# A change to a kernel

A Trainium2 kernel in raw Bass. Each change is traced through the code before it is run; then its result is given, and at the end why.

## The inputs

From the reference program:

~~~python
D_MODEL = 1024
BATCH = 1
SEQ = 512
DEPTH = 2
HEAD_DIM = 64
N_EVEN = (DEPTH + 1) // 2
N_ODD = DEPTH // 2
NORM_EPS = 1e-6
D_FF = ((8 * D_MODEL // 3 + 255) // 256) * 256
POOL_WINDOWS = (2, 4, 8, 16)
POOL_GROUPS = len(POOL_WINDOWS)
POOL_WIDTH = D_MODEL // 4
POOL_GC = POOL_WIDTH // POOL_GROUPS
ATTN_Q_HEADS = (3 * D_MODEL // 4) // HEAD_DIM
ATTN_KV_HEADS = ATTN_Q_HEADS // 3
GQA_GROUP = ATTN_Q_HEADS // ATTN_KV_HEADS
WINDOW = 128
ATTN_BLOCK = 128
ROPE_THETA = 10000.0
EVEN_IN = POOL_WIDTH + (ATTN_Q_HEADS + 2 * ATTN_KV_HEADS) * HEAD_DIM
EVEN_MIX = POOL_WIDTH + ATTN_Q_HEADS * HEAD_DIM
CONV_CH = D_MODEL // 2
CONV_K = 31
SSM_INNER = D_MODEL
SSM_HEAD_DIM = 64
SSM_HEADS = SSM_INNER // SSM_HEAD_DIM
SSM_GROUPS = 4
SSM_STATE = 128
SSM_CONV = 4
SSM_CHUNK = 128
SSM_XBC = SSM_INNER + 2 * SSM_GROUPS * SSM_STATE
ODD_IN = 2 * CONV_CH + SSM_INNER + SSM_XBC + 2 * SSM_HEADS
ODD_MIX = CONV_CH + SSM_INNER
GRID_W = 64
Q_BLOCK = 128
EPS = 1e-6
def setup_inputs(seed=0):
    out = dict(first_inputs(seed))
    for name, value in second_inputs(seed + 1).items():
        if name != "x":
            out[name + "_2"] = value
    return out
def setup_inputs(seed=0):
    import zlib
    import numpy as np
    out = dict(_drawn_inputs(seed))
    spreads = {}
    factors = {'ev_sink': 8.0,
     'cv_ln_b': 4.383,
     'ssm_conv_b': 2.782,
     'q_norm_g_2': 7.412,
     'k_norm_g_2': 7.501,
     'q_a_norm_g_2': 5.779}
    for name, (base, spread) in spreads.items():
        noise = np.random.default_rng([zlib.crc32(name.encode()), seed]).standard_normal(out[name].shape)
        drawn = base * np.exp(spread * noise) if base else spread * noise
        out[name] = jnp.asarray(drawn.astype(out[name].dtype))
    for name, factor in factors.items():
        out[name] = (out[name] * factor).astype(out[name].dtype)
    return out
~~~

## The kernel

This version passes the check below. Parts that the changes do not touch are left out, as marked.

~~~python
from contextlib import ExitStack
import concourse.bass as bass
import numpy as np
from concourse import mybir
P = 128
S = 512
D = 1024
KD = D // P
F = 2816
NF = F // P
EPS = 1e-6
RING = 6
# ... lines 13 to 18 left out
PIECE = 256
# ... lines 20 to 23 left out
ACCS = 5
STAT, SPREAD = 5, 6
TURNED, HEADS = 5, (4, 7)
BEHIND = 3
F2 = 4096
NH = F2 // 2 // P
HD = 64
# ... lines 31 to 39 left out
SH, SG, SN = 16, 4, 128
# ... lines 41 to 43 left out
QR, KR = 3, 2
RAWS = 5
# ... lines 46 to 53 left out
        self.tiles = 0
# ... lines 55 to 60 left out
        self.units = 0
        self.heads = 0
# ... lines 63 to 68 left out
        k.blocks, k.tiles, k.hidden, k.sums, k.squares = self.blocks, self.tiles, self.hidden, self.sums, self.squares
        k.norms, k.xr, k.xn, k.units, k.heads = self.norms, self.xr, self.xn, self.units, self.heads
# ... lines 71 to 84 left out
def build(nc, t, stop=99):
    with ExitStack() as ctx:
        def sb(name, shape, dt=F32):
            return ctx.enter_context(nc.sbuf_tensor(name, shape, dt))
        def sem(name):
            return ctx.enter_context(nc.semaphore(name))
        def over(under, *tensors):
            with ExitStack() as same:
                return [same.enter_context(nc.sbuf_tensor(name, shape, dt)) for name, shape, dt in tensors]
# ... lines 94 to 116 left out
        e_tab, e_wg, e_small, e_nsink, e_mask, e_ident, e_pw, e_u, e_a, e_qk, e_v, m_hi, m_lo = over(
# ... lines 118 to 130 left out
        y_lo, _, z_hi, g_hi = over("hh", *[(n + "_", s, d) for n, s, d in odd_fixed[:-2]], ("y_lo", [P, 2, SG, S], F32R),
# ... lines 132 to 139 left out
        b_tab, b_small, c_hi, c_lo, b_qk, b_va, b_rot, _, b_qn, b_qr, b_kn, b_kr, b_vb = over(
# ... lines 141 to 150 left out
        with ExitStack() as same:
            scores = [same.enter_context(nc.psum_tensor(f"scores{i}", [P, 2, S], F32)) for i in range(2)]
# ... lines 153 to 172 left out
        scores_ready, rowmax_ready, probs_ready = sem("scores_ready"), sem("rowmax_ready"), sem("probs_ready")
        sums_inverted, probs_scaled = sem("sums_inverted"), sem("probs_scaled")
        turned_a, turned_b, copied_a, copied_b = sem("turned_a"), sem("turned_b"), sem("copied_a"), sem("copied_b")
        attended, head_rounded, head_split = sem("attended"), sem("head_rounded"), sem("head_split")
# ... lines 177 to 200 left out
        def half(h):
# ... lines 202 to 214 left out
        def rest_block(pool, g):
            slot, width = g % RING, widths[g]
            pool.wait_ge(w_rounded, g + 1)
            for at in range(0, width, PIECE):
                part = slice(at, min(at + PIECE, width))
# ... lines 220 to 230 left out
        def sum_squares(pe, src, first, mean=0, to=STAT):
# ... lines 232 to 247 left out
        def post_sums_pe(pe, e, h):
            pe.wait_ge(sum_used, 2 + e.sums)
            pe.wait_ge(y_squared, e.at("ysq") - 1 + h)
            for n in (2 * h, 2 * h + 1):
                tok = slice(n * P, (n + 1) * P)
                pe.matmul(bank[STAT][:, n:n + 1], sqsum[:, tok], meancol[:, 0:1], start=n == 0, stop=False,
                          skip_group_check=True)
                mm = pe.matmul(bank[STAT][:, n:n + 1], sq[:, 1, tok], meancol[:, 0:1], start=False, stop=True,
                               skip_group_check=True)
# ... lines 257 to 296 left out
        def tail_square_act(act, c, e, h, y=None):
# ... lines 298 to 300 left out
            else:
                act.wait_ge(*((half_done, e.at("half")) if h == 0 else (blocks_done, block_done(e.blocks - 1))))
                src = bank[(e.tiles - 2 + h) % ACCS][:, 0:HALF]
            act.activation(sq[:, 1, half(h)], src, ACT.Square).then_inc(y_squared, 1)
        def tail_copy_dve(dve, e, h, y, added):
            src = bank[(e.tiles - 2 + h) % ACCS][:, 0:HALF]
            if added:
                dve.wait_ge(*((half_done, e.at("half")) if h == 0 else (blocks_done, block_done(e.blocks - 1))))
                dve.tensor_tensor(y[:, KD - 1, half(h)], y[:, KD - 1, half(h)], src, ALU.add).then_inc(acc_drained, 1)
            else:
                dve.wait_ge(y_squared, e.at("ysq") - 1 + h)
                dve.tensor_copy(y[:, KD - 1, half(h)], src).then_inc(acc_drained, 1)
        def grow_dve(dve, ch, e, gain, y, added, short, low):
# ... lines 314 to 326 left out
            for i in range(2 * KD):
                h, k = divmod(i, KD)
                dve.wait_ge(dve_step, at[i])
                dve.tensor_tensor(x[:, k, half(h)], x[:, k, half(h)], tmp[:, i // 2 % 2, half(i % 2)], ALU.add)\
# ... lines 331 to 342 left out
        def pre_dve(dve, ch, e, gain, prev):
# ... lines 344 to 346 left out
            def low(i):
                h, k = divmod(i, KD)
                dve.wait_ge(xh_ready, c.xn + i + 1)
                dve.scalar_tensor_tensor(out=xl[:, k, half(h)], in0=x[:, k, half(h)], scalar=gains[:, gain, k:k + 1],
                                         in1=xh[:, k, half(h)].bitcast(F32), op0=ALU.mult, op1=ALU.subtract)\
# ... lines 352 to 366 left out
        def pre_act(act, e, gain, first, y=None, short=False):
            c, L = e.copy(), e.blocks
            if not first:
# ... lines 370 to 374 left out
            for i in range(2 * KD):
                h, k = divmod(i, KD)
                if first:
# ... lines 378 to 380 left out
                act.activation(xh[:, k, half(h)], x[:, k, half(h)], ACT.Copy, scale=gains[:, gain, k:k + 1])\
                   .then_inc(xh_ready, 1)
                act.activation(work[:, k, half(h)], x[:, k, half(h)], ACT.Square).then_inc(x_squared, 1)
                if i == (1 if short else 3) and not first:
                    tail_square_act(act, c, e, 1, y)
                if i == (3 if short else 5) and not first:
# ... lines 387 to 389 left out
                if i == KD:
                    round_to(act, L + (FIRST if first else FIRST - 1))
# ... lines 392 to 395 left out
        def pre_pe(pe, e, first, opened):
            B, T = e.blocks, e.tiles
            c = e.copy()
            if not first:
# ... lines 400 to 403 left out
            def high(i, tiles):
                h, k = divmod(i, KD)
                for j in tiles:
                    out, slot = bank[(T + j) % ACCS][:, half(h)], (B + j) % RING
                    pe.matmul(out, w_hi[:, slot, k * P:(k + 1) * P], xh[:, k, half(h)], start=k == 0, stop=False)
                    pe.matmul(out, w_lo[:, slot, k * P:(k + 1) * P], xh[:, k, half(h)], start=False, stop=False)
            def low(i, tiles):
                h, k = divmod(i, KD)
                pe.wait_ge(xl_ready, c.xn + i + 1)
                for j in tiles:
                    out, slot = bank[(T + j) % ACCS][:, half(h)], (B + j) % RING
                    mm = pe.matmul(out, w_hi[:, slot, k * P:(k + 1) * P], xl[:, k, half(h)], start=False, stop=k == KD - 1)
                    if i == 2 * KD - 1:
                        mm.then_inc(blocks_done, 1)
            for i in range(2 * KD):
                if i == SUMS_B and not first:
                    post_sums_pe(pe, e, 1)
                if i == SPREAD_B and not first:
# ... lines 422 to 426 left out
            for j in range(opened, FIRST):
                pe.wait_ge(acc_drained, acc_free(T + j))
                pe.wait_ge(w_rest, B + j + 1)
                for k in range(KD):
# ... lines 431 to 435 left out
                    mm = three(pe, bank[(T + j) % ACCS][:], (B + j) % RING, k, xh[:, k, :], xl[:, k, :], k == 0, k == KD - 1)
# ... lines 437 to 439 left out
        def pre_end(c, first):
            if not first:
# ... lines 442 to 492 left out
        def y_dve(dve, c, m, blk):
            dve.wait_ge(blocks_done, block_done(blk))
            dve.tensor_copy(y[:, m, :], bank[(c.tiles + m) % ACCS][:]).then_inc(acc_drained, 1)
# ... lines 496 to 499 left out
        def out_end(c):
# ... lines 501 to 503 left out
            c.add("half", 1)
        def ffn_sp(sp, c, i):
# ... lines 506 to 509 left out
            for m in range(KD):
                for b, nk in enumerate(DOWN):
                    load(sp, g + 3 * m + b, t["ffn_down"][i, m][:, b * 1024:b * 1024 + nk * P])
        def ffn_pe(pe, c, e):
            B, T = c.blocks, c.tiles
            for j in range(FIRST, 2 * NF):
                pe.wait_ge(acc_drained, acc_free(T + j))
                pe.wait_ge(w_rest, B + j + 1)
                products(pe, bank[(T + j) % ACCS][:], (B + j) % RING, *xs_of(xh, xl, KD), True, True)
            k = c.copy()
            k.blocks, k.tiles = B + 2 * NF, T + 2 * NF
            down = [xs_of(hh, hl, nk, 8 * b) for b, nk in enumerate(DOWN)]
            for m in range(KD - 1):
                pe.wait_ge(acc_drained, acc_free(k.tiles))
                for b, nk in enumerate(DOWN):
                    if m == 0:
                        pe.wait_ge(hl_done, 2 + c.hidden + 8 * b + nk)
                    products(pe, bank[k.tiles % ACCS][:], take_block(pe, k), *down[b], b == 0, b == 2)
# ... lines 528 to 541 left out
        def ffn_dve(dve, ch, c):
            B, T, H = c.blocks, c.tiles, c.hidden
            for n in range(NF):
                dve.wait_ge(blocks_done, block_done(B + 2 * n))
                dve.wait_ge(hl_done, H + n + 1)
                dve.tensor_tensor(sig[:, n % 2, :], bank[(T + 2 * n) % ACCS][:], factor, ALU.mult)\
                   .then_inc(acc_drained, 1)
                dve.wait_ge(blocks_done, block_done(B + 2 * n + 1))
                dve.tensor_tensor(h[:, n % 2, :], bank[(T + 2 * n + 1) % ACCS][:], factor, ALU.mult)\
# ... lines 551 to 573 left out
        def xs_of(hi, lo, n, first=0):
            return [hi[:, first + k, :] for k in range(n)], [lo[:, first + k, :] for k in range(n)]
# ... lines 576 to 580 left out
        def project(pe, c, tile, parts):
            pe.wait_ge(acc_drained, acc_free(tile))
            for b, (hi, lo) in enumerate(parts):
                products(pe, bank[tile % ACCS][:], take_block(pe, c), hi, lo, b == 0, b == len(parts) - 1)
        def y_begin(dve, ch):
            ch.link(dve.memset(sqsum[:], 0.0))
        def out_pe(pe, c, e, parts, first=0):
            for m in range(first, KD - 1):
# ... lines 589 to 599 left out
        def out_dve(dve, ch, c, nblk, g0, y, first=0):
            if first == 0:
                y_begin(dve, ch)
            for m in range(first, KD - 1):
                dve.wait_ge(blocks_done, block_done(g0 + nblk * m + nblk - 1))
                dve.tensor_copy(y[:, m, :], bank[(c.tiles + m) % ACCS][:]).then_inc(acc_drained, 1)
                y_sum(dve, c, m)
        def attend_pe(pe, c, units, turned, fill):
            n = len(units)
            for s in range(n + BEHIND + 1):
                if s in fill:
                    pe.wait_ge(probs_ready, c.units + n)
                    pe.wait_ge(head_split, c.heads + n // 4 - 1)
                    fill[s]()
                if s < n:
# ... lines 615 to 630 stand in the diff
                    for side, (done, free) in enumerate(((turned_a, copied_a), (turned_b, copied_b))):
                        if g:
                            pe.wait_ge(free, g)
                        for j in range(u["keys"] // P):
# ... lines 635 to 646 stand in the diff
                        for side in range(2):
                            mm = pe.matmul(bank[HEADS[hd % 2]][side * HD:(side + 1) * HD, u["n"] * P:(u["n"] + 1) * P],
                                           u["v"][side][j], turned[g % 2][:, side, j * P:(j + 1) * P],
                                           start=j == 0, stop=j == many - 1, skip_group_check=True)
                    mm.then_inc(attended, 1)
        def attend_dve(dve, ch, c, units, turned):
            n = len(units)
            for s in range(n + BEHIND + 3):
                if s < n:
                    u, g = units[s], c.units + s
                    r = red[:, g % 4, :]
                    dve.wait_ge(scores_ready, g + 1)
                    if g >= 4:
                        dve.wait_ge(probs_scaled, g - 3)
                    ch.link(dve.reduce_max(r[:, 0:2], scores[g % 2][:, :, 0:u["keys"]], mybir.AxisListType.X))
# ... lines 662 to 670 left out
                if 0 <= s - 1 < n:
                    u, g = units[s - 1], c.units + s - 1
                    r = red[:, g % 4, :]
                    dve.wait_ge(probs_ready, g + 1)
                    if u["nsink"] is not None:
                        ch.link(dve.tensor_tensor(r[:, 4:6], r[:, 4:6], r[:, 6:8], ALU.add))
                    dve.reciprocal(r[:, 8:10], r[:, 4:6]).then_inc(sums_inverted, 1)
                if 0 <= s - BEHIND < n:
                    u, g = units[s - BEHIND], c.units + s - BEHIND
                    dve.wait_ge(turned_b, g + 1)
                    if g >= 2:
# ... lines 682 to 689 stand in the diff
        def attend_act(act, c, units, turned):
            n = len(units)
            for s in range(n + BEHIND + 2):
                if 0 <= s - BEHIND < n:
                    u, g = units[s - BEHIND], c.units + s - BEHIND
# ... lines 695 to 697 left out
                    act.activation(turned[g % 2][:, 0, 0:u["keys"]], bank[TURNED][:, 0:u["keys"]], ACT.Copy)\
                       .then_inc(copied_a, 1)
                if s < n:
# ... lines 701 to 706 left out
                        act.activation(r[:, 6:8], r[:, 6:8], ACT.Exp)
                    for side in range(2):
                        scale = u["scale"] if u["col"] is None else stat[:, 0, u["col"] + side:u["col"] + side + 1]
                        ins = act.activation(pbuf[:, g % 4, side, 0:u["keys"]], scores[g % 2][:, side, 0:u["keys"]], ACT.Exp,
                                             bias=r[:, 2 + side:3 + side], scale=scale,
# ... lines 712 to 719 stand in the diff
            for s, u in enumerate(units):
                g = c.units + s
                pool.wait_ge(sums_inverted, g + 1)
                p = pbuf[:, g % 4, :, 0:u["keys"]]
                pool.tensor_tensor(p, p, red[:, g % 4, 8:10].unsqueeze(2).broadcast_to([P, 2, u["keys"]]), ALU.mult)\
                    .then_inc(probs_scaled, 1)
        def attend_end(c, units):
            c.units += len(units)
            c.heads += len(units) // 4
        NB = S // P
        def even_units():
            units = []
            for j, pair in enumerate(EVEN_PAIRS):
                keys = pair[0] // 3 // 2
                for n in range(NB):
# ... lines 735 to 742 stand in the diff
                        hi=m_hi[:, 2 + j, :], lo=m_lo[:, 2 + j, :]))
            return units
        even_turned = [tmp, e_u[:, :, 0:S]]
        e_vt = work[:, 0:2, :]
        def even_sp(sp, c):
# ... lines 748 to 763 left out
        def even_pe(pe, c, e):
            k = Counts()
            k.blocks = c.blocks + FIRST
            for n, (kind, i) in list(enumerate(EVEN_ORDER))[FIRST:]:
                tile = c.tiles + n
                out = bank[tile % ACCS][:]
# ... lines 770 to 790 left out
            B, T = c.blocks + 12, c.tiles + len(EVEN_ORDER)
            def columns_of(ks):
                for q in ks:
                    for m in range(OPEN):
                        mm = three(pe, bank[(T + m) % ACCS][:], (B + m) % RING, q, m_hi[:, q, :], m_lo[:, q, :],
                                   q == 0, q == KD - 1)
                        if q == KD - 1:
                            mm.then_inc(blocks_done, 1)
            def pooled_part():
                pe.wait_ge(pool_split, 2)
                pe.wait_ge(w_rest, B + OPEN)
                columns_of((0,))
            attend_pe(pe, c, units, even_turned, {len(units) + BEHIND - 1: pooled_part, len(units) + BEHIND: lambda: columns_of((1,))})
            pe.wait_ge(head_split, c.heads + len(units) // 4 - 1)
            columns_of(range(2, KD - 1))
            pe.wait_ge(head_split, c.heads + len(units) // 4)
            columns_of((KD - 1,))
            k.blocks, k.tiles = B + OPEN, T + OPEN
            out_pe(pe, k, e, [xs_of(m_hi, m_lo, KD)], OPEN)
        def even_act(act, c):
            g = c.blocks
            for n, (kind, i) in enumerate(EVEN_ORDER):
# ... lines 813 to 816 left out
                if kind == "lin" and i >= 2:
                    act.wait_ge(blocks_done, block_done(g - 1))
                    act.activation(raw[:, i % 4, :], bank[(c.tiles + n) % ACCS][:], ACT.Copy).then_inc(raw_copied, 1)
# ... lines 820 to 826 left out
        def even_dve(dve, ch, c):
# ... lines 828 to 837 left out
            def pools(i):
# ... lines 839 to 842 left out
                rows = slice(HD, P) if i == 0 else slice(0, P)
                ch.link(dve.tensor_tensor(b[rows, 2:W - 1], a[rows, 1:W - 2], a[rows, 3:W], ALU.add))
# ... lines 845 to 850 left out
            for n, (kind, i) in enumerate(EVEN_ORDER):
                src = bank[(c.tiles + n) % ACCS][:]
# ... lines 853 to 859 left out
                elif kind == "lin":
                    dve.wait_ge(raw_copied, c.at("raw") + i - 1)
                    dve.tensor_tensor(e_qk[:, i - 2, :], src, e_tab[:, 0:S], ALU.mult).then_inc(acc_drained, 1)
                    if i in (5, 7):
                        pools((i - 5) // 2)
                elif kind == "rot":
# ... lines 866 to 871 left out
                    dve.tensor_tensor(e_qk[:, i - 2, :], e_qk[:, i - 2, :], tmp[:, i % 2, :], ALU.add)\
                       .then_inc(rotated, 1)
                elif kind == "grp":
                    side += 1
                    dve.wait_ge(side_done, side)
                    dve.wait_ge(rotated, sum(k == "rot" for k, _ in EVEN_ORDER[:n]))
# ... lines 878 to 909 left out
        def odd_sp(sp, c):
# ... lines 911 to 916 left out
            for m in range(KD):
                for b, nk in enumerate((8, 4)):
                    load(sp, g + 2 * m + b, t["od_out"][m][:, b * 1024:b * 1024 + nk * P])
        def odd_pool(pool, c):
# ... lines 921 to 926 left out
            for q, j in enumerate(TAPS[1:]):
# ... lines 928 to 966 left out
        def ssm_units():
            return [(4 * grp + head, st) for grp in range(SG) for st in range(4) for head in range(4)]
        def scan_banks(T):
            free = [(T + i) % ACCS for i in range(ACCS)]
            return free[0:2], (free[2], free[4]), ((5, 6), (7, free[3]))
        def odd_pe(pe, c, e):
            k = c.copy()
            k.blocks += FIRST
            rows = work[0:32, 2, :]
            for at, (kind, n) in enumerate(ORDER_ODD):
                tile = c.tiles + at
                out = bank[tile % ACCS]
# ... lines 979 to 983 left out
                if kind == "turn":
                    half, q = divmod(n, 4)
                    pe.wait_ge(xbc_done, 4 * half + 4)
                    for j in range(4):
                        mm = pe.transpose(out[:, j * P:(j + 1) * P], o_x[:, 4 * half + j, q * P:(q + 1) * P], ident[:])
# ... lines 989 to 991 left out
                for q in range(4):
                    tok = slice(q * P, (q + 1) * P)
                    if kind == "tb":
                        mm = pe.matmul(out[0:32, tok], o_dt[:, q, :], ident[:], start=True, stop=True)
                    else:
                        mm = pe.transpose(out[:, q * 32:(q + 1) * 32], rows[:, tok] if kind == "ta" else o_r[:, tok], ident[0:32, 0:32])
# ... lines 998 to 1013 left out
            def scan(p, half):
                head, st = units[2 * p]
                out, wide = bank[outs[head // 2 % 2]], S - st * P
                if half == 0:
                    pe.wait_ge(weighted, p + 1)
                    if st == 0 and head >= 4:
                        pe.wait_ge(pair_read, head // 2 - 1)
                    if p == 1:
                        pe.wait_ge(acc_drained, drained(T - 1))
                for side in range(2):
                    ex, cols = o_e[:, (2 * p + side) % WEIGHTS, :], slice((head + side) * HD, (head + side + 1) * HD)
                    rows = slice(side * HD, (side + 1) * HD)
                    if half == 0:
                        pe.matmul(out[rows, st * P:S], o_xt[:, st, cols], ex[:, 0:wide], start=st == 0, stop=False, skip_group_check=True)
                    else:
                        pe.matmul(out[rows, 0:(st + 1) * P], o_xt[:, st, cols], ex[:, wide:640], start=False, stop=st == 3,
                                  skip_group_check=True).then_inc(scanned, 1)
            group(0)
            for s in range(n + LAG):
                if s < 2:
                    pe.wait_ge(conv_copied, 2 if s == 0 else CONV_T - 1)
                u, late = divmod(s + 1, 4)
                if late == 0 and u < n // 4:
# ... lines 1037 to 1046 left out
                elif late == 2 and u in (MEAN_K, SPREAD_K):
                    group(u)
                if s < n:
                    head, st = units[s]
# ... lines 1051 to 1057 left out
                    for d, (lo, hi, mask) in enumerate(((st * P, S, o_mask[:, 0, :]), (0, (st + 1) * P, o_mask[:, 1, :]))):
                        row = d * SH + head
                        out = bank[decays[s % 2][d]]
                        pe.matmul(out[:, lo:hi], o_pick[:, row:row + 1].to_broadcast([96, P]), o_r3[:, lo:hi],
                                  start=True, stop=True)
                        mm = pe.matmul(out[:, st * P:(st + 1) * P], identb[:], mask, start=False, stop=True,
                                       skip_group_check=True)
# ... lines 1065 to 1068 left out
            first = [bank[(T + m) % ACCS][:] for m in range(2)]
            second = [bank[7][:], bank[6][:]]
            def y_part(j, m):
                b, at = divmod(CONV_T + j, 8)
                three(pe, first[m], (B + 2 * m + b) % RING, at, z_hi[:, j, :], y_lo[:, j % 2, j // 2, :], j == 0, j == KD - 1)
# ... lines 1074 to 1096 left out
        def odd_act(act, c):
# ... lines 1098 to 1105 left out
            for at, (kind, n) in enumerate(ORDER_ODD):
                if kind == "turn":
                    half, q = divmod(n, 4)
                    act.wait_ge(turns_done, n + 1)
                    act.activation(o_xt[:, q, half * S:(half + 1) * S], bank[(T + at) % ACCS][:], ACT.Copy).then_inc(x_turned, 1)
# ... lines 1111 to 1166 left out
            for s, (head, st) in enumerate(ssm_units()):
# ... lines 1168 to 1172 left out
                act.activation(e[:, 0:wide], bank[decays[s % 2][0]][:, st * P:S], ACT.Exp, bias=o_nr[:, st, head:head + 1])
                act.activation(e[:, wide:640], bank[decays[s % 2][1]][:, 0:(st + 1) * P], ACT.Exp,
                               bias=o_nr[:, st, SH + head:SH + head + 1]).then_inc(exps_ready, 1)
# ... lines 1176 to 1194 left out
        def odd_dve(dve, ch, c):
# ... lines 1196 to 1219 left out
            for at, (kind, n) in enumerate(ORDER_ODD):
                src = bank[(T + at) % ACCS]
# ... lines 1222 to 1253 left out
                if n < 2 * CONV_T:
# ... lines 1255 to 1264 left out
                    for _ in range(3 if n >= 4 else 0):
# ... lines 1266 to 1296 left out
                else:
                    i = n - 2 * CONV_T - 17
                    dve.tensor_tensor(o_z[:, i, :], src[:], factor, ALU.mult).then_inc(acc_drained, 1)
                    for _ in range((6, 6, 0, 4, 2, 4, 7, 8)[i]):
# ... lines 1301 to 1319 left out
            cb, outs, _ = scan_banks(T2)
# ... lines 1321 to 1334 left out
            for s in range(1, n + LAG + 2, 2):
                if s < n:
                    head, st = units[s]
# ... lines 1338 to 1341 left out
                    for part, cols in ((slice(0, wide), slice(st * P, S)), (slice(wide, 640), slice(0, (st + 1) * P))):
                        e, size = both[:, :, part], part.stop - part.start
# ... lines 1344 to 1379 left out
            for m in range(2):
                ch.link(dve.tensor_copy(tmp[:, m, :], bank[STAT][:]))
                ch.link(dve.tensor_tensor(tmp[:, m, :], tmp[:, m, :], bank[(T2 + m) % ACCS][:], ALU.mult))
# ... lines 1383 to 1388 left out
        CQ, KV, GK, GQ = 0, 1, 2, 3
# ... lines 1390 to 1396 left out
        TILES2 = [item for item in ORDER2 if item[0] not in STEPS2]
        UPS2 = [item for item in ORDER2 if item[0] in ("upr", "upn")]
        ROTS2 = [item for item in ORDER2 if item[0] in ("rot", "rotkr", "rotup")]
        SIDES2 = 3 + 1
        UP_TILES = (2, 2, 2)
        def mix2_blocks():
# ... lines 1403 to 1423 stand in the diff
                sp.wait_ge(blocks_done, block_done(c.blocks - 1))
                sp.dma_start(b_tab[:], t["tab_b"]).then_inc(tables_loaded, 16)
                sp.dma_start(b_small[:], t["b_small"][i]).then_inc(tables_loaded, 16)
            g = c.blocks
            stream_sp(sp, g, t["b_in"][i], len(LINS2), RING - 1, tables)
            g += len(LINS2)
            w = QR * P
            for b, n in enumerate(UP_TILES):
# ... lines 1432 to 1451 left out
        def stat_cols(i):
            return slice(8 * i, 8 * i + 8) if i < RAWS else slice(8 * RAWS + 4 * (i - RAWS), 8 * RAWS + 4 * (i - RAWS) + 4)
# ... lines 1454 to 1456 left out
        ROOTS2 = {GK: slice(32, 48), GQ + 3: slice(0, 32)}
        def rotated_tile(kind, i):
            if kind == "rotkr":
                return b_kr[:], ("kr", 0)
            if kind == "rotup":
                return b_qr[:, i, :], ("upr", i)
            return b_qk[:, i, :], ("qk", i) if i < 4 else ("spread", i)
        def mix2_pe(pe, c, e):
# ... lines 1465 to 1467 left out
            def sums(s):
# ... lines 1469 to 1475 left out
                for n in range(4):
                    tok = slice(n * P, (n + 1) * P)
                    if s < GK:
                        mm = pe.matmul(bank[STAT][:, col + n:col + n + 1], src[:, tok], meancol[:, mean:mean + 1],
                                       start=s == 0 and n == 0, stop=True, skip_group_check=True)
                    else:
                        mm = pe.matmul(bank[STAT][:, col + 2 * n:col + 2 * n + 2], src[:, tok], meancol[:, 4:6],
                                       start=False, stop=True, skip_group_check=True)
                mm.then_inc(squares_summed, 1)
            n = -1
            for kind, i in ORDER2:
# ... lines 1487 to 1492 left out
                out = bank[tile % ACCS][:]
# ... lines 1494 to 1547 left out
                else:
# ... lines 1549 to 1551 left out
                    tok = slice(i * P, (i + 1) * P)
                    for q in range(KR):
                        wh, wl = (w[:, vb_slot, q * S:(q + 1) * S] for w in (w_hi, w_lo))
                        pe.matmul(out, c_hi[:, QR + q, tok], wh, start=q == 0, stop=False)
                        pe.matmul(out, c_hi[:, QR + q, tok], wl, start=False, stop=False)
                        mm = pe.matmul(out, c_lo[:, QR + q, tok], wh, start=False, stop=q == KR - 1)
                    mm.then_inc(blocks_done if i == 3 else up_done, 1)
            pe.wait_ge(acc_drained, drained(c.tiles + len(TILES2) - 1))
            pe.wait_ge(rotated, c.at("rotated") + len(ROTS2))
            k.tiles = c.tiles + len(TILES2)
            units = grouped_units() + latent_units()
            def gate():
                project(pe, k, k.tiles, [xs_of(xh, xl, KD)])
                k.tiles += 1
            attend_pe(pe, k, units, mix2_turned, {len(units) + BEHIND - 1: gate, len(units) + BEHIND: gate})
            for m in range(KD):
                if m:
                    gate()
                    gate()
                else:
                    pe.wait_ge(head_split, c.heads + len(units) // 4)
                slot = take_block(pe, k)
                for q, (hi, lo) in enumerate(((ya_hi, ya_lo), (yb_hi, yb_lo))):
                    pe.wait_ge(acc_drained, acc_free(k.tiles))
                    out = bank[k.tiles % ACCS][:]
                    for j in range(4):
                        at = (4 * q + j) * P
                        wh, wl = w_hi[:, slot, at:at + P], w_lo[:, slot, at:at + P]
                        pe.matmul(out, wh, hi[:, j, :], start=j == 0, stop=False)
                        pe.matmul(out, wh, lo[:, j, :], start=False, stop=False)
                        mm = pe.matmul(out, wl, hi[:, j, :], start=False, stop=j == 3)
# ... lines 1583 to 1587 left out
        def mix2_act(act, c, layer):
# ... lines 1589 to 1591 left out
            for kind, i in ORDER2:
# ... lines 1593 to 1601 left out
                if kind in ("qk", "cq", "kv"):
# ... lines 1603 to 1606 left out
                    dst = b_qk[:, i, :] if kind == "qk" else c_raw[:, i if kind == "cq" else QR + i, :]
# ... lines 1608 to 1617 left out
            attend_act(act, k, grouped_units() + latent_units(), mix2_turned)
# ... lines 1619 to 1633 left out
        def mix2_dve(dve, ch, c):
# ... lines 1635 to 1639 left out
            for kind, i in ORDER2:
                if kind == "add":
                    first, many = (0, QR) if i == CQ else (QR, KR)
                    dve.wait_ge(x_squared, c.at("sq") + first + many)
                    for q in range(first + 1, first + many):
                        ins = dve.tensor_tensor(b_sq(first), b_sq(first), b_sq(q), ALU.add)
                        if q < first + many - 1:
# ... lines 1647 to 1659 left out
                src = bank[(T + n) % ACCS]
# ... lines 1661 to 1665 left out
                if kind == "qk":
                    dve.tensor_tensor(b_qk[:, i, :], src[:], factor, ALU.mult).then_inc(acc_drained, 1)
# ... lines 1668 to 1670 left out
                elif kind == "kr":
                    dve.tensor_tensor(b_kr[:], src[:], factor, ALU.mult).then_inc(acc_drained, 1)
# ... lines 1673 to 1678 left out
                elif kind == "spread" and i < RAWS:
                    side += 1
                    dve.wait_ge(side_done, side)
                    dve.scalar_tensor_tensor(out=b_qk[:, i, :], in0=b_qk[:, i, :], scalar=b_small[:, 1:2], in1=src[:],
                                             op0=ALU.mult, op1=ALU.mult).then_inc(acc_drained, 1)
                elif kind == "spread":
                    side += 1
                    dve.wait_ge(side_done, side)
                    many = QR if i == RAWS else KR
                    for q in range(many):
# ... lines 1689 to 1691 left out
                        dve.scalar_tensor_tensor(out=tmp[:, j % 2, :], in0=c_raw[:, j, :], scalar=b_small[:, 2 + j:3 + j],
                                                 in1=src[:], op0=ALU.mult, op1=ALU.mult)\
                           .then_inc(acc_drained if q == many - 1 else cn_ready, 1)
# ... lines 1695 to 1698 left out
                elif kind in ("rot", "rotkr", "rotup"):
                    side, rots = side + 1, rots + 1
                    dst, _ = rotated_tile(kind, i)
# ... lines 1702 to 1712 left out
                elif kind in ("upr", "upn"):
# ... lines 1714 to 1718 left out
                    dve.tensor_copy(b_qr[:, i, :] if kind == "upr" else b_qn[:, i, :], src[:]).then_inc(acc_drained, 1)
                elif kind == "kn":
# ... lines 1721 to 1724 left out
                    dve.tensor_copy(b_kn[:, i, :], src[:]).then_inc(acc_drained, 1)
# ... lines 1726 to 1732 left out
            attend_dve(dve, ch, k, grouped_units() + latent_units(), mix2_turned)
            T += len(TILES2)
            G, g = KD * L, B + len(LINS2) + 5
            for m in range(KD):
                for q in range(2):
                    dve.wait_ge(blocks_done, block_done(g + 3 * m + q))
                    dve.tensor_tensor(work[:, q, :], bank[(T + 4 * m + q) % ACCS][:], factor, ALU.mult).then_inc(acc_drained, 1)
# ... lines 1740 to 1743 left out
                dve.tensor_tensor(work[:, 2, :], work[:, 0, :], bank[(T + 4 * m + 2) % ACCS][:], ALU.mult).then_inc(acc_drained, 1)
                dve.tensor_tensor(work[:, 3, :], work[:, 1, :], bank[(T + 4 * m + 3) % ACCS][:], ALU.mult).then_inc(acc_drained, 1)
# ... lines 1746 to 1757 left out
        def ffn2_sp(sp, c, i):
            g = c.blocks
            for part in range(2):
                stream_sp(sp, g, t["b_ffn_up"][i, part], NH)
                stream_sp(sp, g + NH, t["b_ffn_down"][i, part], 2 * KD)
                g += NH + 2 * KD
        def ffn2_pe(pe, c, e):
            k = c.copy()
            for part in range(2):
                for j in range(FIRST * (1 - part), NH):
                    k.blocks = c.blocks + part * (NH + 2 * KD) + j
                    project(pe, k, c.tiles + part * (NH + KD) + j, [xs_of(xh, xl, KD)])
                k.tiles = c.tiles + part * (NH + KD) + NH
                down = [xs_of(hh2, hl2, 8, 8 * b) for b in range(2)]
                for m in range(KD - part):
                    pe.wait_ge(acc_drained, acc_free(k.tiles))
                    for b in range(2):
                        if m == 0:
                            pe.wait_ge(hl_done, 2 + c.hidden + NH * part + 8 * (b + 1))
                        products(pe, bank[k.tiles % ACCS][:], take_block(pe, k), *down[b], b == 0, b == 1)
                    k.tiles += 1
            tail_pe(pe, k, e, down)
        def ffn2_act(act, c, e):
            B, T, H = c.blocks, c.tiles, c.hidden
            for part in range(2):
# ... lines 1783 to 1791 left out
                if part == 0:
# ... lines 1793 to 1799 left out
        def ffn2_dve(dve, ch, c):
            B, T, H = c.blocks, c.tiles, c.hidden
            for part in range(2):
                for j in range(NH):
# ... lines 1804 to 1806 left out
                    dve.scalar_tensor_tensor(out=sig[:, j % 2, :], in0=bank[(T + j) % ACCS][:], scalar=0.0,
# ... lines 1808 to 1814 left out
                if part:
                    y_begin(dve, ch)
                for m in range(KD - part):
                    dve.wait_ge(blocks_done, block_done(B + 2 * m + 1))
                    if part == 0:
                        dve.tensor_copy(y_b[:, m, :], bank[(T + m) % ACCS][:]).then_inc(acc_drained, 1)
                    else:
                        dve.tensor_tensor(y_b[:, m, :], y_b[:, m, :], bank[(T + m) % ACCS][:], ALU.add)\
# ... lines 1823 to 1828 left out
        for kind, _ in PHASES:
# ... lines 1830 to 1842 left out
        def _(sp):
            c = Counts()
            sp.dma_start(gains[:], t["gains"]).then_inc(gains_loaded, 16)
            for n, (kind, i) in enumerate(PHASES):
# ... lines 1847 to 1858 left out
            for i in range(2 * KD):
                h, k = divmod(i, KD)
                sp.wait_ge(x_ready, c.xr + i + 1)
                sp.dma_start(t["out"][:, k, half(h)], x[:, k, half(h)]).then_inc(stored, 16)
            sp.wait_ge(stored, 16 * 2 * KD)
        @block.gpsimd
        def _(pool):
# ... lines 1866 to 1884 left out
        def _(pe):
# ... lines 1886 to 1906 left out
        def _(act):
            c = Counts()
            for i in range(PIECES):
                h, q = divmod(i, PIECES // 2)
                piece = slice(q * KD // 2, (q + 1) * KD // 2)
                act.dma_start(x[:, piece, half(h)], t["x"][:, piece, half(h)]).then_inc(x_loaded[i], 16)
# ... lines 1913 to 1935 left out
        def _(dve):
            c = Counts()
            ch = Chain(dve, dve_step)
            dve.sem_inc(acc_drained, ACCS)
# ... lines 1940 to 1981 left out
def rotation(n, width, first=0):
# ... lines 1983 to 1987 left out
def second_table():
    f = np.float32
    row, col = np.repeat(np.arange(S // 64), 64).astype(f), np.tile(np.arange(64), S // 64).astype(f)
    def angles(dim):
        half = dim // 2
# ... lines 1993 to 1998 left out
def lay_out(a):
    r = {}
    r["x"] = np.ascontiguousarray(a["x"][0].T.reshape(KD, P, S).transpose(1, 0, 2))
    gate, up, down = a["ffn_w_gate"], a["ffn_w_up"], a["ffn_w_down"]
# ... lines 2003 to 2016 left out
    for g in range(4):
        half = slice(g % 2 * HD, g % 2 * HD + HD)
# ... lines 2019 to 2079 left out
~~~

## The check

Each version is built for the chip and then run in the instruction-level simulator with its race detector on. The run must end, and the outputs must be finite and agree with the reference within bounds. A version can fail by a data race, a semaphore race, a deadlock, NaN or inf, wrong values, a read of memory that it has not written, or a refusal by the build. The simulator fills memory that was never written with NaN and refuses most reads of bytes that still belong to an earlier tile.

## Change 1, to the kernel above

~~~diff
--- before.py
+++ after.py
@@ -615,16 +615,15 @@
                     u, g = units[s], c.units + s
                     if g >= 2:
                         pe.wait_ge(probs_ready, g - 1)
-                    many = len(u["q"][0])
-                    for part in range(many):
-                        for side in range(2):
-                            mm = pe.matmul(scores[g % 2][:, side, 0:u["keys"]], u["q"][side][part], u["k"][side][part],
-                                           start=part == 0, stop=part == many - 1)
+                    for side in range(2):
+                        mm = pe.matmul(scores[g % 2][:, side, 0:u["keys"]], u["q"][side], u["k"][side],
+                                       start=u["opens"], stop=u["closes"], skip_group_check=True)
                     for side in range(2):
                         for at, mask in u["masks"]:
                             mm = pe.matmul(scores[g % 2][:, side, at:at + P], e_ident[:], e_mask[:, mask, :], start=False,
                                            stop=True, skip_group_check=True)
-                    mm.then_inc(scores_ready, 1)
+                    if not u["joint"]:
+                        mm.then_inc(scores_ready, 1)
                 if 0 <= s - BEHIND < n:
                     u, g = units[s - BEHIND], c.units + s - BEHIND
                     pe.wait_ge(probs_scaled, g + 1)
@@ -635,12 +634,20 @@
                             mm = pe.transpose(bank[TURNED + side][:, j * P:(j + 1) * P],
                                               pbuf[:, g % 4, side, j * P:(j + 1) * P], ident[:])
                         mm.then_inc(done, 1)
+                if s < n and units[s]["joint"]:
+                    u, g = units[s], c.units + s
+                    pe.wait_ge(probs_ready, g)
+                    for q, (query, key) in enumerate(u["joint"]):
+                        mm = pe.matmul(scores[(g + q // 2) % 2][:, q % 2, 0:u["keys"]], query, key, start=q >= 2, stop=q < 2,
+                                       skip_group_check=True)
+                        if q == 1:
+                            mm.then_inc(scores_ready, 1)
                 if 0 <= s - BEHIND - 1 < n:
                     u, g = units[s - BEHIND - 1], c.units + s - BEHIND - 1
                     pe.wait_ge(copied_a, g + 1)
                     pe.wait_ge(copied_b, g + 1)
-                    hd = c.heads + (s - BEHIND - 1) // 4
-                    if (s - BEHIND - 1) % 4 == 0 and hd >= 2:
+                    hd = c.heads + u["head"]
+                    if u["n"] == 0 and hd >= 2:
                         pe.wait_ge(head_split, hd - 1)
                     many = u["keys"] // P
                     for j in range(many):
@@ -682,8 +689,8 @@
                         dve.wait_ge(attended, g - 1)
                     dve.tensor_copy(turned[g % 2][:, 1, 0:u["keys"]], bank[TURNED + 1][:, 0:u["keys"]]).then_inc(copied_b, 1)
                 e = s - BEHIND - 2
-                if 0 <= e < n and e % 4 == 3:
-                    u, hd = units[e], c.heads + e // 4
+                if 0 <= e < n and units[e]["n"] == 3:
+                    u, hd = units[e], c.heads + units[e]["head"]
                     dve.wait_ge(head_rounded, hd + 1)
                     dve.tensor_tensor(u["lo"], bank[HEADS[hd % 2]][:], u["hi"].bitcast(F32), ALU.subtract)\
                        .then_inc(head_split, 1)
@@ -712,8 +719,8 @@
                                              accum_out=r[:, 4 + side:5 + side])
                     ins.then_inc(probs_ready, 1)
                 e = s - BEHIND - 1
-                if 0 <= e < n and e % 4 == 3:
-                    u, g, hd = units[e], c.units + e, c.heads + e // 4
+                if 0 <= e < n and units[e]["n"] == 3:
+                    u, g, hd = units[e], c.units + e, c.heads + units[e]["head"]
                     act.wait_ge(attended, g + 1)
                     act.activation(u["hi"], bank[HEADS[hd % 2]][:], ACT.Copy).then_inc(head_rounded, 1)
         def attend_pool(pool, c, units):
@@ -735,8 +742,9 @@
                     lo, hi = max(n - 1, 0), min(n + 1, NB - 1)
                     halves = (slice(0, HD), slice(HD, P))
                     units.append(dict(
-                        q=[[e_qk[half, 2 + j, n * P:(n + 1) * P]] for half in halves],
-                        k=[[e_qk[half, keys, lo * P:(hi + 1) * P]] for half in halves],
+                        q=[e_qk[half, 2 + j, n * P:(n + 1) * P] for half in halves],
+                        k=[e_qk[half, keys, lo * P:(hi + 1) * P] for half in halves],
+                        opens=True, closes=True, joint=None, head=j,
                         keys=(hi - lo + 1) * P, scale=HD ** -0.5, col=None, n=n, nsink=e_nsink[:, j, :],
                         masks=[((m - lo) * P, mask) for m, mask in ((n - 1, 0), (n + 1, 1)) if lo <= m <= hi],
                         v=[[e_v[:, keys, m * P + half.start:m * P + half.stop] for m in range(lo, hi + 1)] for half in halves],
@@ -1403,21 +1411,22 @@
             return [1024] * len(LINS2) + [n * QR * P for n in UP_TILES] + [1024, 1024] + [1024] * (3 * KD) + [1024] * KD
         def grouped_units():
             halves = (slice(0, HD), slice(HD, P))
-            return [dict(q=[[b_qk[half, j, n * P:(n + 1) * P]] for half in halves], k=[[b_qk[half, 4, :]] for half in halves],
+            return [dict(q=[b_qk[half, j, n * P:(n + 1) * P] for half in halves], k=[b_qk[half, 4, :] for half in halves],
+                         opens=True, closes=True, joint=None, head=j,
                          keys=S, col=8 * j + 2 * n, n=n, nsink=None, masks=[],
                          v=[[b_va[:, m * P + half.start:m * P + half.stop] for m in range(4)] for half in halves],
                          hi=ya_hi[:, j, :], lo=ya_lo[:, j, :])
                     for j in range(4) for n in range(4)]
         def latent_units():
             halves = (slice(0, HD), slice(HD, P))
-            quarters = [slice(32 * i, 32 * i + 32) for i in range(4)]
-            return [dict(q=[[b_qn[halves[side], j, n * P:(n + 1) * P],
-                             b_qr[quarters[(2 * j + side) % 4], j // 2, n * P:(n + 1) * P]] for side in range(2)],
-                         k=[[b_kn[halves[side], j, :], b_kr[quarters[(2 * j + side) % 4], :]] for side in range(2)],
+            rows = [slice(32 * i, 32 * i + 32) for i in range(4)]
+            return [dict(q=[b_qn[half, j, n * P:(n + 1) * P] for half in halves], k=[b_kn[half, j, :] for half in halves],
+                         opens=j % 2 == 0, closes=j % 2 == 1, head=4 + j,
+                         joint=[(b_qr[r, j // 2, n * P:(n + 1) * P], b_kr[r, :]) for r in rows] if j % 2 == 0 else None,
                          keys=S, scale=QK ** -0.5, col=None, n=n, nsink=None, masks=[],
                          v=[[b_vb[:, j, m * P + side * HD:m * P + (side + 1) * HD] for m in range(4)] for side in range(2)],
                          hi=yb_hi[:, j, :], lo=yb_lo[:, j, :])
-                    for j in range(4) for n in range(4)]
+                    for first in (0, 2) for n in range(4) for j in (first, first + 1)]
         mix2_turned = [tmp, b_turned]
         def mix2_sp(sp, c, i):
             def tables():
~~~

### Trace

1. The hunks in order.
- attend_pe scores: one matmul per side on `scores[g % 2]`, with `start=u["opens"], stop=u["closes"]`. `scores_ready` is incremented there only when `u["joint"]` is empty.
- attend_pe, after the transposes: four joint matmuls (32 rows each) into both `scores` tensors, a new wait on `probs_ready`, and an increment of `scores_ready` at q == 1. The head index becomes `c.heads + u["head"]`, and the `head_split` wait now fires at `u["n"] == 0`.
- attend_dve and attend_act: head ends are found by `n == 3`, touching `head_rounded`, `head_split` and banks 4 and 7.
- even_units and grouped_units: flat q and k, plus opens, closes, joint and head.
- latent_units: the same keys, and a new order `for first in (0, 2) for n in range(4) for j in (first, first + 1)`.

2. Scores on PE. even_units has 6 pairs × 4 = 24 units, so mix2 starts at units 24 and heads 6. It has 16 grouped and 16 latent units, so the latent ones are local 16..31, g = 40..55, and the opener of each pair has even g.
- Local 16 (g = 40): after `probs_ready` >= 39 the nope matmuls go to scores[0] with start True, stop False. The joint block waits for `probs_ready` >= 40, so the exp of g = 39 has finished reading scores[1].
- q = 0, 1 close scores[0] and the increment brings `scores_ready` to 41. q = 2, 3 open scores[1] with start True.
- Local 17 adds its nope part to scores[1] with start False, stop True, and brings the semaphore to 42.

Each side is 512 fp32, exactly one 2 KiB bank, so a start clears only its own side's bits. The accumulation is sound.

3. Are the operands of the joint block the right ones? For even j, the old quarter `(2 * j + side) % 4` gives 0 and 1, and for j + 1 it gives 2 and 3. `rows` in order q = 0..3 gives the same pairs, and `b_qr[..., j // 2, ...]` is shared by j and j + 1. Each matmul takes 32 rows of both operands at the same start partition, 0, 32, 64 or 96. The four outputs lie in four different banks, so the neighbouring row tiles in the joint block do not meet in a bank. The Trainium skill's PSUM page warns of different row tiles writing one bank at once. The q = 2 write (rows 64-95) and the later nope write (rows 0-63) share a bank, but one takes 32 rows and the other 64, so they are not of one tiling mode. No wrong value is seen here.

4. Can the joint wait block a cycle? At PE stage s it needs the exp of unit s - 1, which ACT issues in its stage s - 1. That exp needs `scores_ready` from PE stage s - 1 (for an opener, incremented inside that stage) and DVE's maximum. ACT's copy of unit s - 4 needs `turned_a` from PE stage s - 1. Nothing printed there asks for PE's later work. ACT's and DVE's omitted lines are not judged.

5. Head banks. Latent heads are c.heads + 4 + j = 10, 11, 12, 13, in banks 4, 7, 4, 7. The order of locals is 16: head 10, 17: head 11, ..., 22: head 10 with n = 3, 23: head 11 with n = 3, 24: head 12, ..., 30: head 12 with n = 3, 31: head 13 with n = 3.
- Head 11 opens at local 17, PE stage 21, and waits for `head_split` >= 10. Head 9 ends at local 15: PE attends it at stage 19, ACT rounds it at stage 19, DVE splits it at stage 20. DVE's stage 20 needs scores 20 and turned 17, both from PE stage 20. The wait is met.
- Head 12 opens at local 24, PE stage 28, and waits for >= 11. Head 10 ends at local 22, attended at stage 26 and split at DVE stage 27. It is met.
- Head 13 at PE stage 29 waits for >= 12; local 23 is split at DVE stage 28. It is met.

Two heads in flight occupy two different banks, so one's start does not clear the other's bits.

6. The diff leaves the fill gate in attend_pe alone, and it also counts heads:
`if s in fill:` / `pe.wait_ge(probs_ready, c.units + n)` / `pe.wait_ge(head_split, c.heads + n // 4 - 1)` / `fill[s]()`.
mix2 passes keys `len(units) + BEHIND - 1` and `len(units) + BEHIND`, with n = 32, hence s = 34 and 35. The first wait asks for `head_split` >= 6 + 8 - 1 = 13. Is the thirteenth increment available at the top of stage 34?

`head_split` rises once per unit with n == 3: locals 3, 7, 11, 15, 22, 23, 30, 31, giving 7, 8, 9, 10, 11, 12, 13, 14. The value 13 therefore belongs to local 30.

7. What does local 30's increment need? DVE first executes `dve.wait_ge(head_rounded, hd + 1)` with hd = 12. ACT produces that only after `act.wait_ge(attended, g + 1)` with g = 54, so `attended` must reach 55. PE increments `attended` for local 30 in the block `0 <= s - BEHIND - 1 < n`, at s = 34, which stands below the fill gate in the same iteration. When PE reaches the gate at stage 34 it has issued attention up to stage 33, local 29, so `attended` is at most 54.

The chain closes: PE holds for `head_split` 13, DVE for `head_rounded` 13, ACT for `attended` 55, and PE's increment is behind its own wait. No other printed line increments these three semaphores.

8. Why did the gate hold with the old order? Head 12 then ended at local 27, attended at PE stage 31 and split at DVE stage 32, before stage 34. The interleaving moved that end to local 30. The even phase keeps its order: n = 24, the gate at stage 26 wants its fifth head, ending at local 19, attended at stage 23. It passes.

9. Does anything fail earlier? Even and grouped units have opens and closes True and joint None, so they issue the same matmuls as before, and their `head` equals the old quotient by 4. The latent matmuls of stages 16 to 33 use sound waits and banks. Flattened q and k are single APs indexed by side, consistent with the new calls. The build has no visible illegal operand.

10. The forecast is a hang in the second mixer, at PE stage 34 of attend_pe, where the unchanged `head_split` wait needs attention of local unit 30 that PE issues only afterwards. It is independent of timing and ranks above the row-tile proximity of step 3.

Verdict before the run: it deadlocks (chance of passing: 3 in 100).

### Result

The version deadlocked.

~~~text
DeadlockException: Deadlock detected!
simulate(): machine quiescent with 17 timeline(s) still parked — deadlock:
  core 0 I-16591: parked on SemWait { wait: SyncWait { sync_type: semaphore, id: 157, ant_name: Some("head_split"), wait_mode: sem_ge_imm, wait_value: Some(13), wait_reg: None }, receive_overhead_ns: 12 }
  core 0 I-26106: parked on SemWait { wait: SyncWait { sync_type: semaphore, id: 151, ant_name: Some("turned_a"), wait_mode: sem_ge_imm, wait_value: Some(56), wait_reg: None }, receive_overhead_ns: 4 }
  core 0 I-31008: parked on SemWait { wait: SyncWait { sync_type: semaphore, id: 152, ant_name: Some("turned_b"), wait_mode: sem_ge_imm, wait_value: Some(56), wait_reg: None }, receive_overhead_ns: 11 }
  core 0 I-3268: parked on SemWait { wait: SyncWait { sync_type: semaphore, id: 113, ant_name: Some("w_rounded"), wait_mode: sem_ge_imm, wait_value: Some(364), wait_reg: None }, receive_overhead_ns: 35 }
[cut]
~~~

## Trying a fix

Steps 6 and 7 found it: `head_split` 13 is PE's fill gate at stage 34; `turned_a` and `turned_b` at 56 are local 31's transposes, behind that gate. A repair must issue local 30's attention first while still guarding bank 4, so the gate goes after it. The message is cut.

~~~diff
--- before.py
+++ after.py
@@ -608,8 +608,4 @@
             n = len(units)
             for s in range(n + BEHIND + 1):
-                if s in fill:
-                    pe.wait_ge(probs_ready, c.units + n)
-                    pe.wait_ge(head_split, c.heads + n // 4 - 1)
-                    fill[s]()
                 if s < n:
                     u, g = units[s], c.units + s
@@ -657,4 +653,8 @@
                                            start=j == 0, stop=j == many - 1, skip_group_check=True)
                     mm.then_inc(attended, 1)
+                if s in fill:
+                    pe.wait_ge(probs_ready, c.units + n)
+                    pe.wait_ge(head_split, c.heads + n // 4 - 1)
+                    fill[s]()
         def attend_dve(dve, ch, c, units, turned):
             n = len(units)
~~~

At the end of stage 34 PE has issued local 31's transposes and local 30's attention, so ACT can round head 12 and DVE can split it without later PE work. Both waits keep their values, and the fills keep their order in both phases. The even fills also move within their stages, where bank 4 is free by the same wait. Left-out drain waits and a fault hidden by the deadlock are the remaining risks; a pass is likely. Chance of passing: 85 in 100.

The patched version passed the check.

The run confirms that the deadlock is gone and the joint scores pass; nothing ran on a chip. The patch cures the fault but over-orders: it also puts the even fills, which passed before, and the second fill of the mixer, at stage 35, behind the attention issued in their stages, which they need not follow. "A repair must issue local 30's attention first" is too strong: `bank[tile % ACCS]` needs that only for bank 4. The keys in `mix2_pe` were another place (not run): both gates under the last key, `len(units) + BEHIND`, would also come after local 30's attention.

## Why change 1 failed

The deciding rule comes from the code: a wait that stands in PE's own stream ahead of the only work that can lead to its increment can never end. Before the change, whole heads ran one after another, so the last head but one ended four units before the last unit. A chip would hang too (not run); the Trainium skill's page on debugging hangs names unsatisfiable semaphore waits as a cause.

The trace in hindsight. The forecast was right, and steps 6 and 7 decided it.

Step 7 is false in where the other engines stop: "DVE for `head_rounded` 13, ACT for `attended` 55". DVE's stage 34 first needs `turned_b` >= 56 for unit 31, and its head end for unit 30 comes only in stage 35. ACT's stage 34 likely starts with the same wait on `turned_a`, on a left-out line. The message prints both 56s. The cycle on `head_split` stands either way.

The values 13 and at most 54 for `attended`, and the old end at unit 27, recount correctly. The patched version shows that the joint scores and the head order pass once the cycle is gone. It does not settle the row-tile question of step 3 for the chip.

To carry over. When a change reorders the units of a software pipeline, recompute every wait threshold derived from a count of finished groups, including unchanged fill hooks. Check that the unit giving that increment is issued before the wait on the same engine.
